# A change to a kernel

A Trainium2 kernel in raw Bass. Each change is traced through the code before it is run; then its result is given, and at the end why.

## The inputs

From the reference program:

~~~python
D_MODEL = 1024
BATCH = 1
SEQ = 512
DEPTH = 2
SSM_WIDTH = D_MODEL // 4
MLSTM_WIDTH = D_MODEL // 4
NSA_WIDTH = D_MODEL // 2
D_MIX = SSM_WIDTH + MLSTM_WIDTH + NSA_WIDTH
SSM_GROUP = 16
SSM_GROUPS = SSM_WIDTH // SSM_GROUP
SSM_STATE = 64
DT_MIN = 1e-3
DT_MAX = 1e-1
MLSTM_HEADS = 4
MLSTM_HEAD_DIM = MLSTM_WIDTH // MLSTM_HEADS
MLSTM_CHUNK = 128
MLSTM_CONV = 4
NSA_HEAD_DIM = 64
NSA_HEADS = NSA_WIDTH // NSA_HEAD_DIM
NSA_KV_GROUPS = 2
NSA_KV_WIDTH = NSA_KV_GROUPS * NSA_HEAD_DIM
CMP_BLOCK = 32
CMP_STRIDE = 16
CMP_HIDDEN = 256
SEL_BLOCK = 64
SEL_TOPN = 8
WINDOW = 256
Q_BLOCK = 128
FORCE_SCORE = 1e4
NEG_INF = -1e30
ROPE_THETA = 500000.0
ROPE_DIMS = NSA_HEAD_DIM // 4
D_FF = 4 * D_MODEL
EPS = 1e-6
D_IN = SSM_WIDTH + 4 * MLSTM_WIDTH + 2 * MLSTM_HEADS + NSA_WIDTH + 6 * NSA_KV_WIDTH + 3 * NSA_HEADS
kernel_name = 'hybrid_s5_mlstm_nsa_sandwich'
F32 = jnp.float32
~~~

The reference program's inputs, by name, type and shape:

~~~text
x: float32 [1, 512, 1024]
positions: int32 [1, 512]
ln_mix_pre: float32 [2, 1024]
ln_mix_post: float32 [2, 1024]
ln_mlp_pre: float32 [2, 1024]
ln_mlp_post: float32 [2, 1024]
w_in: float32 [2, 1024, 2592]
w_out: float32 [2, 1024, 1024]
ssm_lambda_re: float32 [2, 16, 64]
ssm_lambda_im: float32 [2, 16, 64]
ssm_b_re: float32 [2, 16, 64, 16]
ssm_b_im: float32 [2, 16, 64, 16]
ssm_c_re: float32 [2, 16, 16, 64]
ssm_c_im: float32 [2, 16, 16, 64]
ssm_d: float32 [2, 256]
ssm_log_dt: float32 [2, 16]
ssm_w_glu: float32 [2, 256, 256]
mlstm_conv: float32 [2, 4, 512]
mlstm_b_i: float32 [2, 4]
mlstm_b_f: float32 [2, 4]
cmp_pe_k: float32 [2, 32, 64]
cmp_w1_k: float32 [2, 2048, 256]
cmp_w2_k: float32 [2, 256, 64]
cmp_pe_v: float32 [2, 32, 64]
cmp_w1_v: float32 [2, 2048, 256]
cmp_w2_v: float32 [2, 256, 64]
gn_ssm: float32 [2, 256]
gn_mlstm: float32 [2, 256]
gn_nsa: float32 [2, 512]
mlp_w1: float32 [2, 1024, 4096]
mlp_w2: float32 [2, 4096, 1024]
~~~

## The kernel

This version passes the check below. Parts that the changes do not touch are left out, as marked.

~~~python
from contextlib import ExitStack
import concourse.bass as bass
from concourse import mybir
F32 = mybir.dt.float32
F32R = mybir.dt.float32r
I32 = mybir.dt.int32
ALU = mybir.AluOpType
ACT = mybir.ActivationFunctionType
AX = mybir.AxisListType.X
P = 128
DEPTH, D, T = 2, 1024, 512
NT = T // P
KD = D // P
SSM, MLS, NSA = D // 4, D // 4, D // 2
# ... lines 15 to 17 left out
MH, HD, KCONV = 4, 64, 4
NH, NGR = NSA // HD, 2
R = NH // NGR
CB, CS_, CHID = 32, 16, 256
NCMP = T // CS_ - CB // CS_ + 1
# ... lines 23 to 30 left out
ZV, ZO, ZI, ZFG, ZQ = 0, MLS, 2 * MLS, 2 * MLS + MH, 2 * MLS + 2 * MH
ZKC = ZQ + NSA
GW = NGR * HD
ZVC, ZKS, ZVS, ZKW, ZVW = (ZKC + n * GW for n in range(1, 6))
ZG = ZKC + 6 * GW
R_PRE, R_MLP, R_GN, R_D, R_CONV = 0, 8, 16, 24, 26
# ... lines 37 to 40 left out
NROW = R_DT + NJ
# ... lines 42 to 52 left out
COMPRESSED, SELECTED, WINDOW = range(3)
# ... lines 54 to 63 left out
def absolute(dve, out, x):
    return dve.scalar_tensor_tensor(out, x, -1.0, x, ALU.mult, ALU.max)
# ... lines 66 to 91 left out
def build(nc, t, out):
    ctx = ExitStack()
    with ctx:
        at = [nc.sbuf_base]
        place = {}
        def over(name, shape, under, dt=F32):
            return nc.alloc_sbuf_tensor_at(name, shape, dt, offset=place[under])
        def sb(name, shape, dt=F32):
            place[name] = at[0]
            size = 4
            for n in shape[1:]:
                size *= n
            size = (size + 31) // 32 * 32
            tensor = nc.alloc_sbuf_tensor_at(name, shape, dt, offset=at[0])
            at[0] += size
            return tensor
# ... lines 108 to 118 left out
        mask = sb("mask", [P, 512])
        wmask = sb("wmask", [P, 384])
        cmask = sb("cmask", [P, NT, 32])
# ... lines 122 to 130 left out
        sel = sb("sel", [MH, MH, P])
        sel2 = sb("sel2", [MH, 2, P])
        keep = sb("keep", [MH, T])
# ... lines 134 to 141 left out
        pcol = sb("pcol", [P, NROW])
        dt8 = sb("dt8", [NROW, 2])
        gateb = sb("gateb", [MH, 2])
        wglu = sb("wglu", [P, 2, SSM])
        w2c = sb("w2c", [P, 2, 2, HD])
# ... lines 147 to 152 left out
        su = sb("su", [P, 2, T])
        qkr = sb("qkr", [P, 4, KCONV - 1 + T])
        ytok = over("ytok", [P, NT, MLS + NSA], "fbuf")
        work = at[0]
        vr = sb("vr", [P, NJ, T])
        vi = over("vi", [P, NJ, T], "fbuf")
# ... lines 159 to 162 left out
        bTl = over("bTl", [P, 4, P], "bd", F32R)
        place["behind gpost"] = place["gpost"] + 2 * T * 4
        suh = over("suh", [P, 2, T], "gpost", F32R)
        sul = over("sul", [P, 2, T], "behind gpost", F32R)
        cb = sb("cb", [P, 2, 2, P])
        cT = sb("cT", [P, 2, 2, P])
        tmp = sb("tmp", [P, 4, T])
        s5_end = at[0]
        at[0] = work
        tang = sb("tang", [P, NJ, L + 1])
        tnum = sb("tnum", [P, NJ, L + 1])
        assert at[0] <= work + NJ * T * 4
        tred = over("tred", [P, NJ, L + 1], "fbuf")
        at[0] = work
        qk = sb("qk", [P, 4, T])
        wT = sb("wT", [P, MH, T])
        kw = sb("kw", [P, NT, MH, HD])
        va = sb("va", [P, NT, MH, HD + 1])
        nu = sb("nu", [P, NT, MH, HD + 1])
        so = sb("so", [P, NT, MLS])
        rows = over("rows", [MH, 8, T], "xl")
        msr = sb("msr", [MH, NT])
        colt = sb("colt", [P, 4, NT, MH])
        cst = sb("cst", [P, 2, HD + 1])
        dec = sb("dec", [P, 2, NT])
        mden = sb("mden", [P, 2, NT, MH])
        mtmp = sb("mtmp", [P, MH, HD + 1])
        mls_end = at[0]
        at[0] = work
        qa = over("qa", [P, NT, R, NGR, HD], "xh")
        flat = over("flat", [P, 2, CB // 2, NGR, NCMP], "wl")
        qh = sb("qh", [P, R, T], F32R)
# ... lines 195 to 201 stand in the diff
        place["behind ytok"] = place["fbuf"] + NT * (MLS + NSA) * 4
        hg = over("hg", [P, 4, NGR * NCMP], "behind ytok")
        place["behind rtmp"] = place["behind qa"] + 4 * NT * NH * ROT * 4
        gate = over("gate", [P, NT, 3 * NH], "behind rtmp")
        am = sb("am", [P, 4, 12])
        cf = sb("cf", [P, 2, 12])
        diag = over("diag", [P, 2, 3, R, P], "xl", F32R)
        place["behind diag"] = place["xl"] + 2 * 3 * R * P * 4
        kch = over("kch", [P, NGR, P], "behind diag", F32R)
        place["behind kch"] = place["behind diag"] + NGR * P * 4
        kcl = over("kcl", [P, NGR, P], "behind kch", F32R)
        pT = over("pT", [P, 4, R, P], "xh")
        prod = sb("prod", [P, 2, R, 3, HD])
        junkz = over("junkz", [P, 512], "z")
        gsq = over("gsq", [P, NT, MLS + NSA], "z")
# ... lines 217 to 219 left out
        fh = sb("fh", [P, FF // 2 // P, T], F32R)
        fl = sb("fl", [P, FF // 2 // P, T], F32R)
        act_t = sb("act_t", [P, 2, T])
        sq_t = sb("sq_t", [P, 2, T])
        mlp_end = at[0]
        ps = [ctx.enter_context(nc.psum_tensor(f"ps{n}", [P, 512], F32)) for n in range(8)]
# ... lines 226 to 229 left out
            return made, range(numbers[0], numbers[0] + len(numbers))
        once, _ = sems("x_landed pool_made rope_ready rope_trig setup_steps stored")
        s, layer_sems = sems("""
            rows_landed params_landed raw_landed0 raw_landed1 raw_landed2 raw_landed3 raw_landed4 raw_landed5
            w_hi w_lo w_used whole_used evacuated f_sum f_gain
            act_steps dve_steps cols_turned cols_ready ssq msq rms normed turned x_hi x_lo h_new
# ... lines 236 to 242 stand in the diff
            g_sq g_ms g_rt g_y""")
        raw_landed = [s[f"raw_landed{n}"] for n in range(NRAW)]
        def chain(engine, semaphore):
            count = [0]
            def link(instruction):
                count[0] += 1
                instruction.then_inc(semaphore, 1)
                engine.wait_ge(semaphore, count[0])
            return link
        wmaskT_f = over("wmaskT_f", [P, 3, P], "z")
        cmaskT_f = over("cmaskT_f", [P, NT, P], "su")
        with nc.Block() as block:
# ... lines 255 to 261 left out
            def _(pool):
                link = chain(pool, once["pool_made"])
# ... lines 264 to 266 left out
                for tile, value in ((ident, 0.0), (mask, 0.0), (wmask, 0.0), (cmask, 0.0), (cvalid, 1.0), (nident, 0.0),
# ... lines 268 to 275 left out
                keep_where(mask[:, 384:512], [[-1, P]], 0, 1, NEG)
                keep_where(wmask[:, 256:384], [[-1, P]], 0, 1, NEG)
                keep_where(wmask[:, 0:128], [[1, P]], -1, -1, NEG)
                keep_where(cmask[:], [[P, NT], [-CS_, 32]], 1 - CB, 1, NEG)
# ... lines 280 to 284 left out
                keep_where(cmaskT_f[:], [[0, NT], [0, P]], NCMP - 1, -1, NEG)
# ... lines 286 to 288 left out
                keep_where(sel[:], [[-1, MH], [0, P]], 0, 1, 1.0, ALU.not_equal)
# ... lines 290 to 295 left out
            def _(dve):
# ... lines 297 to 312 left out
                absolute(dve, cosr[:], sinr[:]).then_inc(once["rope_ready"], 1)
# ... lines 314 to 319 left out
        with nc.Fori(0, DEPTH) as layer:
            with nc.Block() as block:
# ... lines 322 to 360 left out
                N_VA = 4 + 1 + 2 * NT + 2
                @block.sync
                def _(sp):
                    def load(tile, src, slow=False, landed="params_landed"):
                        params.append(sp.dma_start(tile, src, allow_slow_non_contiguous=slow).then_inc(s[landed], 16))
                    def load_unit(n):
                        src, kind, width = units[n]
# ... lines 368 to 373 left out
                    for row, src in (
                        (R_PRE, t["ln_mix_pre"][layer].rearrange("(k p) -> k p", p=P)),
                        (R_MLP, t["ln_mlp_pre"][layer].rearrange("(k p) -> k p", p=P)),
                        (R_GN, t["gn_ssm"][layer].rearrange("(k p) -> k p", p=P)),
                        (R_GN + 2, t["gn_mlstm"][layer].rearrange("(k p) -> k p", p=P)),
                        (R_GN + 4, t["gn_nsa"][layer].rearrange("(k p) -> k p", p=P)),
                        (R_D, t["ssm_d"][layer].rearrange("(k p) -> k p", p=P)),
                        (R_CONV, t["mlstm_conv"][layer].rearrange("k (c p) -> (k c) p", p=P)),
# ... lines 382 to 394 left out
                    load(gateb[:, 0:1], t["mlstm_b_i"][layer].unsqueeze(1), True)
                    load(gateb[:, 1:2], t["mlstm_b_f"][layer].unsqueeze(1), True)
                    load(wglu[:], t["ssm_w_glu"][layer].rearrange("(c p) n -> p c n", p=P))
                    load(w2c[:, 0], t["cmp_w2_k"][layer].rearrange("(c p) n -> p c n", p=P))
                    load(w2c[:, 1], t["cmp_w2_v"][layer].rearrange("(c p) n -> p c n", p=P))
# ... lines 400 to 409 left out
                def _(pool):
                    def split_low(k):
                        pool.wait_ge(s["w_hi"], k + 1)
                        n = splits[k]
                        width = units[n][2]
                        pool.tensor_tensor(wl[:, k % NSPLIT, 0:width], unit_tile(n), wh[:, k % NSPLIT, 0:width].bitcast(F32),
                                           ALU.subtract).then_inc(s["w_lo"], 1)
                    pool.memset(qkr[:, :, 0:KCONV - 1], 0.0).then_inc(s["m_pad"], 1)
# ... lines 418 to 423 stand in the diff
                    for i in range(NT):
# ... lines 425 to 439 stand in the diff
                        slot = v % 2
                        pool.wait_ge(s["n_max"], R * (v + 1))
                        if v >= 2:
                            pool.wait_ge(s["n_shifted"], att_end[v - 2])
                        for kind in (COMPRESSED, WINDOW):
                            shift = am[:, v % 4].rearrange("p (r k) -> p k r", k=3)[:, kind].unsqueeze(2)
                            pool.tensor_tensor(diag[:, slot, kind], nident[:].unsqueeze(1).to_broadcast([P, R, P]),
                                               shift.to_broadcast([P, R, P]), ALU.mult).then_inc(s["n_diag_rest"], 1)
                    def summed(v):
                        i, g = tile_of[v], v % NGR
                        to = ytok[:, i, MLS + g * R * HD:MLS + (g + 1) * R * HD].rearrange("p (r d) -> p r d", r=R)
                        pool.wait_ge(s["n_o"], v + 1)
                        pool.tensor_tensor(to, prod[:, v % 2, :, 0], prod[:, v % 2, :, 1], ALU.add).then_inc(s["n_y"], 1)
                        pool.wait_ge(s["n_y"], 2 * v + 1)
                        pool.tensor_tensor(to, to, prod[:, v % 2, :, 2], ALU.add).then_inc(s["n_y"], 1)
# ... lines 455 to 472 left out
                def _(act):
                    link = chain(act, s["act_steps"])
                    def split_high(k):
                        n = splits[k]
                        width = units[n][2]
# ... lines 478 to 480 left out
                        act.activation(wh[:, k % NSPLIT, 0:width], unit_tile(n), ACT.Copy).then_inc(s["w_hi"], 1)
# ... lines 482 to 498 left out
                    def square(src, into, squares=junk):
                        if squared[0]:
                            act.wait_ge(s["ssq"], squared[0])
                        act.activation(squares[:, 0:src.shape[-1]], src, ACT.Square, accum_out=into).then_inc(s["ssq"], 1)
# ... lines 503 to 512 left out
                    def turned_high(first, gains, count0):
                        for k in range(KD):
                            act.wait_ge(s["turned"], first + k + 1)
                            act.activation(xh[:, k], ps[k][:], ACT.Identity, scale=pcol[:, gains + k:gains + k + 1]).then_inc(
                                s["x_hi"], 1)
                    def take_in(b):
                        for n in range(in_banks[b]):
# ... lines 520 to 523 left out
                            if b == 0 and n < 2:
                                act.activation(su[:, n], ps[n][:], ACT.Copy)
                                last = act.activation(suh[:, n], ps[n][:], ACT.Copy)
                            elif b < 2:
                                last = act.activation(qkr[:, 2 * b + n % 2, KCONV - 1:], ps[n][:], ACT.Copy)
# ... lines 529 to 537 left out
                    def s5_dt():
                        act.activation(small[:, S_DT], pcol[:, R_DT:R_DT + NJ], ACT.Exp).then_inc(s["s5_dt"], 1)
# ... lines 540 to 556 left out
                    for n in range(2):
                        act.wait_ge(s["s5_ypre"], n + 1)
                        act.activation(tmp[:, 2 + n], tmp[:, n], ACT.Gelu_apprx_tanh).then_inc(s["s5_gelu"], 1)
                    for n in range(2):
                        act.wait_ge(s["s5_glu"], n + 1)
                        act.activation(tmp[:, n], ps[6 + n][:], ACT.Sigmoid).then_inc(s["s5_sig"], 1)
                    for n in range(2):
                        act.wait_ge(s["s5_ms"], n + 1)
                        act.activation(tmp[:, n], ps[4 + n][:], ACT.Sqrt, bias=consts[:, 1:2]).then_inc(s["s5_rt"], 1)
                    for n in range(4):
                        act.wait_ge(s["m_conv"], n + 1)
                        act.activation(qk[:, n], qk[:, n], ACT.Silu).then_inc(s["m_qk"], 1)
                    act.activation(so[:], z[:, :, ZO:ZO + MLS], ACT.Sigmoid).then_inc(s["m_so"], 1)
                    act.activation(gate[:], z[:, :, ZG:ZG + 3 * NH], ACT.Sigmoid).then_inc(s["n_gate"], 1)
                    act.wait_ge(s["m_fx"], 1)
                    link(act.activation(rows[:, 6], rows[:, 6], ACT.Exp, scale=-1.0))
                    act.activation(rows[:, 6], rows[:, 6], ACT.Ln, bias=1.0).then_inc(s["m_ln"], 1)
                    act.wait_ge(s["m_rows"], 1)
                    act.activation(rows[:, 5:8], rows[:, 5:8], ACT.Exp).then_inc(s["m_exp"], 1)
                    for n in range(4):
                        act.wait_ge(s["whole_used"], len(wholes))
                        act.activation(hg[:, n], ps[6][:, n * NGR * NCMP:(n + 1) * NGR * NCMP], ACT.Gelu_apprx_tanh).then_inc(s["n_hid"], 1)
                    act.wait_ge(s["n_rope"], 2)
                    for i in range(NT):
                        act.activation(qa[:, i].rearrange("p r g d -> p g r d"),
                                       z[:, i, ZQ:ZQ + NSA].rearrange("p (g r d) -> p g r d", g=NGR, r=R),
                                       ACT.Copy).then_inc(s["n_qa"], 1)
                    for head in range(MH):
                        act.wait_ge(s["m_arg"], head + 1)
                        act.activation(wT[:, head], wT[:, head], ACT.Exp).then_inc(s["m_w"], 1)
                    for r in range(R):
                        act.wait_ge(s["n_qT"], r + 1)
# ... lines 589 to 601 stand in the diff
                    last.then_inc(s["n_kch"], 1)
                    def head_squares(v):
                        act.wait_ge(s["n_y"], 2 * (v + 1))
                        act.activation(gsq[:, tile_of[v]], ytok[:, tile_of[v]], ACT.Square).then_inc(s["g_sq"], 1)
                    for k in range(N_IN, N_IN + NSPLIT - 1):
                        split_high(k)
# ... lines 608 to 618 left out
                    for k in range(2):
                        act.activation(xh[:, k], su[:, k], ACT.Copy).then_inc(s["x_hi"], 1)
                    for k in range(2, KD):
                        act.wait_ge(s["turned"], KD + k - 1)
                        act.activation(xh[:, k], ps[k][:], ACT.Identity, scale=pcol[:, R_GN + k:R_GN + k + 1]).then_inc(
# ... lines 624 to 672 left out
                def _(dve):
# ... lines 674 to 677 left out
                    def root_mean(n):
# ... lines 679 to 681 left out
                        dve.tensor_scalar(stat[:, 1, :], stat[:, 0, :], 1.0 / D, EPS, ALU.mult, ALU.add).then_inc(s["msq"], 1)
# ... lines 683 to 693 left out
                    def post_norm(n, which):
                        root_mean(n)
                        for i in range(NT):
                            if which:
                                dve.wait_ge(s["f_gain"], NT + i + 1)
                            dve.scalar_tensor_tensor(h[:, i], fbuf[:, i], stat[:, 1, i:i + 1], h[:, i], ALU.mult,
                                                     ALU.add).then_inc(s["h_new"], 1)
# ... lines 701 to 704 left out
                    dve.tensor_copy(prow[R_DT:R_DT + NJ, :].rearrange("j (g p) -> j g p", g=2),
                                    dt8[R_DT:R_DT + NJ, :].unsqueeze(2).to_broadcast([NJ, 2, NP_])).then_inc(s["cols_turned"], 1)
                    dve.wait_ge(s["cols_turned"], 2)
                    dve.tensor_copy(pcol[:], ps[7][:, 0:NROW]).then_inc(s["cols_ready"], 1)
# ... lines 709 to 715 left out
                    absolute(dve, sm_(S_ABS), sm_(S_R)).then_inc(s["s5_ang"], 1)
# ... lines 717 to 727 left out
                    absolute(dve, tang[:], tred[:]).then_inc(s["s5_phase"], 1)
# ... lines 729 to 777 left out
                    for j in range(NJ):
# ... lines 779 to 784 left out
                        tt(by_chunk(tmp[:, 3]), re_, sin_, ALU.mult).then_inc(s["s5_rot"], 1)
# ... lines 786 to 789 left out
                    for c in range(NT):
                        for j in range(NJ):
                            decay = sm_(S_MAG)[:, j:j + 1].to_broadcast([P, L])
                            for v, start in ((vr, S_IRE), (vi, S_IIM)):
                                part = v[:, j, c * L:(c + 1) * L]
                                last = dve.tensor_tensor_scan(part, decay, part,
                                                              sm_(start)[:, j:j + 1] if c else 0.0, ALU.mult, ALU.add)
                        link(last)
                        if c < NT - 1:
# ... lines 799 to 804 left out
                            link(tt(sm_(S_IIM), sm_(S_T2), sm_(S_T3), ALU.add))
                    for j in range(NJ):
                        cos_, sin_ = cos_sin(j)
                        re_, im_ = by_chunk(vr[:, j]), by_chunk(vi[:, j])
                        tt(by_chunk(tmp[:, 0]), re_, cos_, ALU.mult)
                        tt(by_chunk(tmp[:, 1]), im_, sin_, ALU.mult)
                        tt(by_chunk(tmp[:, 2]), im_, cos_, ALU.mult)
                        link(tt(by_chunk(tmp[:, 3]), re_, sin_, ALU.mult))
                        link(tt(vr[:, j], tmp[:, 0], tmp[:, 1], ALU.subtract))
                        tt(vi[:, j], tmp[:, 2], tmp[:, 3], ALU.add).then_inc(s["s5_x"], 1)
                        dve.wait_ge(s["s5_x"], j + 1)
                    dve.wait_ge(s["s5_x"], NJ)
                    def rope(x, heads):
# ... lines 818 to 820 left out
                        cos_, sin_ = (v[:].unsqueeze(2).to_broadcast(shape) for v in (cosr, sinr))
# ... lines 822 to 827 left out
                        return tt(x2, ts[2], ts[3], ALU.add)
                    dve.wait_ge(s["bank_out"], sum(in_banks))
                    rope(z[:, :, ZKC:ZKC + GW].rearrange("p i (a d) -> p i a d", d=HD), NGR).then_inc(s["n_rope"], 1)
                    dve.wait_ge(s["n_rope"], 1)
                    for n in range(2):
                        dve.wait_ge(s["s5_y"], n + 1)
                        dve.scalar_tensor_tensor(tmp[:, n], su[:, n], pcol[:, R_D + n:R_D + n + 1], ps[4 + n][:], ALU.mult,
                                                 ALU.add).then_inc(s["s5_ypre"], 1)
                    for kv, pe_row in ((0, R_PEK), (1, R_PEV)):
                        dve.wait_ge(s["n_kT"], 1 + kv)
                        for g in range(NGR):
                            src = ps[2 + kv][g * HD:(g + 1) * HD, :].rearrange("p (m q) -> p q m", q=CS_)
                            for q in range(2):
                                to = slice(q * HD, (q + 1) * HD)
                                for half in range(2):
                                    js = slice(half * 8, half * 8 + 8)
                                    last = tt(flat[to, kv, js, g, :], src[:, q::2, half:half + NCMP],
                                              pcol[to, pe_row + half * 8:pe_row + half * 8 + 8].unsqueeze(2).to_broadcast(
                                                  [HD, 8, NCMP]), ALU.add)
                        last.then_inc(s["n_flat"], 1)
                    for n in range(2):
                        dve.wait_ge(s["s5_sig"], n + 1)
                        link(tt(su[:, n], tmp[:, 2 + n], tmp[:, n], ALU.mult))
                        tt(tmp[:, n], su[:, n], su[:, n], ALU.mult).then_inc(s["s5_sq"], 1)
                    for n in range(2):
                        dve.wait_ge(s["s5_rt"], n + 1)
# ... lines 854 to 868 stand in the diff
                    absolute(dve, rows[:, 6], rows[:, 5]).then_inc(s["m_fx"], 1)
                    dve.wait_ge(s["bank_out"], sum(in_banks))
                    link(rope(z[:, :, ZQ:ZQ + NSA].rearrange("p i (a d) -> p i a d", d=HD), NH))
                    for a in (ZKS, ZKW):
                        last = rope(z[:, :, a:a + GW].rearrange("p i (a d) -> p i a d", d=HD), NGR)
                        if a != ZKW:
                            link(last)
                    last.then_inc(s["n_rope"], 1)
                    dve.wait_ge(s["m_ln"], 1)
                    link(dve.scalar_tensor_tensor(rows[:, 1], rows[:, 5], 0.0, rows[:, 6], ALU.min, ALU.subtract))
                    dve.tensor_tensor_scan(rows[:, 2], keep[:], rows[:, 1], 0.0, ALU.mult, ALU.add)
                    link(dve.tensor_tensor_scan(rows[:, 3], rows[:, 1], rows[:, 0], 0.0, ALU.add, ALU.max))
                    tt(rows[:, 4], rows[:, 2], rows[:, 3], ALU.subtract)
                    tt(rows[:, 0], rows[:, 0], rows[:, 2], ALU.subtract)
                    dve.memset(msr[:, 0:1], 0.0)
                    link(dve.tensor_copy(msr[:, 1:NT], rows[:, 3, L - 1:T - 1:L]))
                    crow = [MH, NT, L]
                    tt(by_chunk(rows[:, 5]), by_chunk(rows[:, 4]), msr[:].unsqueeze(2).to_broadcast(crow), ALU.add)
                    tt(by_chunk(rows[:, 6]), by_chunk(rows[:, 0]),
                       by_chunk(rows[:, 4])[:, :, L - 1:L].to_broadcast(crow), ALU.add)
                    dve.tensor_scalar(rows[:, 7], rows[:, 3], -1.0, None, ALU.mult).then_inc(s["m_rows"], 1)
                    dve.wait_ge(s["m_colT"], 1)
                    dve.tensor_copy(dec[:], ps[3][:, 0:2 * NT].rearrange("p (a c) -> p a c", a=2))
                    link(dve.tensor_copy(colt[:], ps[2][:, 0:4 * NT * MH].rearrange("p (a c n) -> p a c n", a=4, c=NT)))
                    dve.tensor_scalar(colt[:, 2], colt[:, 2], HD ** -0.5, None, ALU.mult).then_inc(s["m_cols"], 1)
                    dve.wait_ge(s["m_cols"], 1)
                    for head in range(MH):
                        dve.wait_ge(s["m_bc"], head + 1)
                        for c in range(NT):
                            span = slice(c * L, (c + 1) * L)
                            last = dve.scalar_tensor_tensor(wT[:, head, span], ps[4 + head][:, span],
                                                            colt[:, 0, c, head:head + 1], maskT[:], ALU.add, ALU.add)
                        last.then_inc(s["m_arg"], 1)
                    for n in range(2):
                        dve.wait_ge(s["m_kT"], n + 1)
                        tt(kw[:, :, 2 * n:2 * n + 2], ps[n][:].rearrange("p (c a d) -> p c a d", c=NT, a=2),
                           colt[:, 2, :, 2 * n:2 * n + 2].unsqueeze(3).to_broadcast([P, NT, 2, HD]), ALU.mult).then_inc(s["m_kw"], 1)
                    for head in range(MH):
                        dve.wait_ge(s["m_s"], head + 1)
                        dve.wait_ge(s["m_w"], head + 1)
                        dve.scalar_tensor_tensor(wT[:, head], ps[4 + head][:], HD ** -0.5, wT[:, head], ALU.mult,
                                                 ALU.mult).then_inc(s["m_p"], 1)
                    W1 = HD + 1
                    for c in range(NT):
                        dve.wait_ge(s["m_chunk"], c + 1)
                        if c == 0:
                            dve.tensor_copy(cst[:], ps[2][:, 0:2 * W1].rearrange("p (a d) -> p a d", a=2)).then_inc(s["m_state"], 1)
                            dve.tensor_copy(nu[:, 0], ps[0][:, 0:MH * W1].rearrange("p (n d) -> p n d", n=MH)).then_inc(s["m_nu"], 1)
                            continue
                        if c < NT - 1:
                            dve.wait_ge(s["m_state"], 2 * c - 1)
                            for a in range(2):
                                dve.scalar_tensor_tensor(cst[:, a], cst[:, a], dec[:, a, c:c + 1], ps[2][:, a * W1:(a + 1) * W1],
                                                         ALU.mult, ALU.add).then_inc(s["m_state"], 1)
                        for odd in range(2):
                            link(tt(mtmp[:, odd::2], ps[1 + 2 * odd][:, 0:2 * W1].rearrange("p (n d) -> p n d", n=2),
                                    colt[:, 1, c, odd::2].unsqueeze(2).to_broadcast([P, 2, W1]), ALU.mult))
                        tt(nu[:, c], mtmp[:], ps[0][:, 0:MH * W1].rearrange("p (n d) -> p n d", n=MH), ALU.add).then_inc(
                            s["m_nu"], 1)
                    dve.wait_ge(s["m_nu"], NT)
                    link(absolute(dve, mden[:, 0], nu[:, :, :, HD]))
                    link(tt(mden[:, 0], mden[:, 0], colt[:, 3], ALU.max))
                    link(dve.reciprocal(mden[:, 1], mden[:, 0]))
                    dve.wait_ge(s["m_so"], 1)
                    for i in range(NT):
                        yt = ytok[:, i, 0:MLS].rearrange("p (n d) -> p n d", n=MH)
                        link(tt(yt, nu[:, i, :, 0:HD], mden[:, 1, i].unsqueeze(2).to_broadcast([P, MH, HD]), ALU.mult))
                    for i in range(NT):
                        last = tt(ytok[:, i, 0:MLS], ytok[:, i, 0:MLS], so[:, i], ALU.mult)
                    last.then_inc(s["m_out"], 1)
# ... lines 939 to 944 stand in the diff
                            rows_ = slice(g * HD, (g + 1) * HD)
                            last = tt(ksl[rows_, n, g], ps[5 + n][rows_, :], ksh[rows_, n, g].bitcast(F32), ALU.subtract)
                        last.then_inc(s["n_k"], 1)
                    dve.wait_ge(s["n_kch"], 1)
# ... lines 949 to 969 stand in the diff
                        last.then_inc(s["n_max"], 1)
                    def diagonals(v):
                        slot = v % 2
                        if v >= 2:
                            dve.wait_ge(s["n_shifted"], att_end[v - 2])
                        dve.wait_ge(s["n_max"], R * (v + 1))
                        shift = am[:, v % 4].rearrange("p (r k) -> p k r", k=3)[:, SELECTED].unsqueeze(2)
                        tt(diag[:, slot, SELECTED], nident[:].unsqueeze(1).to_broadcast([P, R, P]),
                           shift.to_broadcast([P, R, P]), ALU.mult).then_inc(s["n_diag"], 1)
                    def gated(v):
# ... lines 980 to 987 left out
                        link(tt(cf[:, slot], cf[:, slot], gate[:, i, 3 * R * g:3 * R * (g + 1)], ALU.mult))
                        if i == 0:
                            for r in range(R):
                                one = cf[:, slot, 3 * r + COMPRESSED:3 * r + COMPRESSED + 1]
                                last = tt(one, one, cvalid[:], ALU.mult)
                            link(last)
                        for n in range(2):
                            last = tt(prod[:, slot, 2 * n:2 * n + 2].rearrange("p r k d -> p (r k) d"), o[n][:, :, 0:HD],
                                      cf[:, slot, 6 * n:6 * n + 6].unsqueeze(2).to_broadcast([P, 6, HD]), ALU.mult)
# ... lines 997 to 1007 left out
                    heads = MH + NH
                    for n, i in enumerate(tile_of[::NGR]):
                        dve.wait_ge(s["g_sq"], n + 1)
                        last = dve.tensor_reduce(gst[:, 2, i], gsq[:, i].rearrange("p (n d) -> p n d", d=HD), AX, ALU.add)
                    link(last)
                    dve.tensor_scalar(gst[:, 0], gst[:, 2], 1.0 / HD, EPS, ALU.mult, ALU.add).then_inc(s["g_ms"], 1)
                    dve.wait_ge(s["g_rt"], 1)
                    link(dve.reciprocal(gst[:, 2], gst[:, 1]))
                    for i in tile_of[::NGR]:
                        yt = ytok[:, i].rearrange("p (n d) -> p n d", d=HD)
                        tt(yt, yt, gst[:, 2, i].unsqueeze(2).to_broadcast([P, heads, HD]), ALU.mult).then_inc(s["g_y"], 1)
                    for k in range(2):
                        dve.wait_ge(s["x_hi"], KD + k + 1)
                        tt(xl[:, k], su[:, k], xh[:, k].bitcast(F32), ALU.subtract).then_inc(s["x_lo"], 1)
# ... lines 1022 to 1048 left out
                    for half in range(2):
                        b = B_DOWN[1] + half
                        dve.wait_ge(s["w_used"], blocks[b][0] + blocks[b][1])
                        for i in range(NT):
                            into = fbuf[:, i, 512 * half:512 * half + 512]
                            tt(into, into, ps[4 * (b % 2) + i][:], ALU.add).then_inc(s["f_sum"], 1)
                    post_norm(3, 1)
                @block.tensor
                def _(pe):
                    def product(b, inputs=None, between=()):
                        first, deep, on_features, width = blocks[b]
# ... lines 1060 to 1154 left out
                    last.then_inc(s["m_gateT"], 1)
# ... lines 1156 to 1159 left out
                    pe.wait_ge(s["n_rope"], 1)
                    keys_turned(2, ZKC)
                    keys_turned(3, ZVC)
                    pe.wait_ge(s["s5_gelu"], 2)
                    for m in range(2):
                        for c in range(2):
                            last = pe.matmul(ps[6 + m][:], wglu[:, c, m * P:(m + 1) * P], tmp[:, 2 + c], start=c == 0, stop=c == 1)
                        last.then_inc(s["s5_glu"], 1)
                    for m in range(2):
                        pe.wait_ge(s["s5_sq"], m + 1)
                        pe.matmul(ps[4 + m][:], bones[:], tmp[:, m], start=True, stop=True).then_inc(s["s5_ms"], 1)
                    pe.wait_ge(s["s5_sig"], 2)
                    pe.wait_ge(s["n_flat"], 2)
                    for k, n in enumerate(wholes):
                        kv, j0 = k // (len(wholes) // 2), 2 * (k % (len(wholes) // 2))
                        pe.wait_ge(raw_landed[n % NRAW], 16 * (n // NRAW + 1))
                        for jj in range(2):
                            for c in range(2):
                                col = (2 * kv + c) * NGR * NCMP
                                last = pe.matmul(ps[6][:, col:col + NGR * NCMP],
# ... lines 1180 to 1184 left out
                    pe.wait_ge(s["m_exp"], 1)
                    for a, row in enumerate((0, 5, 6, 7)):
                        for c in range(NT):
                            col = (a * NT + c) * MH
                            pe.transpose(ps[2][:, col:col + MH], rows[:, row, c * L:(c + 1) * L], ident[0:MH, 0:MH])
                    for a in range(2):
                        last = pe.matmul(ps[3][:, a * NT:(a + 1) * NT], sel2[:, a], rows[:, 5, L - 1:T:L], start=True, stop=True)
                    last.then_inc(s["m_colT"], 1)
                    pe.wait_ge(s["s5_rt"], 2)
                    pe.wait_ge(s["n_hid"], 4)
                    for head in range(MH):
                        pe.matmul(ps[4 + head][:], sel[:, head], rows[:, 4], start=True, stop=True).then_inc(s["m_bc"], 1)
                    pe.wait_ge(s["m_qk"], 4)
                    for n in range(2):
                        for c in range(NT):
                            last = pe.transpose(ps[n][:, c * L:(c + 1) * L], qk[:, 2 + n, c * L:(c + 1) * L], ident[:])
                        last.then_inc(s["m_kT"], 1)
                    for head in range(MH):
                        pe.wait_ge(s["m_arg"], head + 1)
                        rows_ = slice(HD * (head % 2), HD * (head % 2) + HD)
                        for c in range(NT):
                            span = slice(c * L, (c + 1) * L)
                            last = pe.matmul(ps[4 + head][:, span], qk[rows_, 2 + head // 2, span], qk[rows_, head // 2, span],
                                             start=True, stop=True)
                        last.then_inc(s["m_s"], 1)
                    W1 = HD + 1
                    pe.wait_ge(s["m_kw"], 2)
                    pe.wait_ge(s["m_va"], 1 + NT)
                    pe.wait_ge(s["m_cols"], 1)
                    for c in range(NT):
                        span = slice(c * L, (c + 1) * L)
# ... lines 1216 to 1218 left out
                        for head in range(MH):
                            if c == 0:
                                pe.wait_ge(s["m_p"], head + 1)
                            rows_ = slice(HD * (head % 2), HD * (head % 2) + HD)
                            cols = slice(head * W1, (head + 1) * W1)
                            last = pe.matmul(ps[0][:, cols], wT[:, head, span], va[:, c, head], start=True, stop=True)
                            if c:
                                cols = slice(head // 2 * W1, (head // 2 + 1) * W1)
                                last = pe.matmul(ps[1 + 2 * (head % 2)][:, cols], qk[rows_, head // 2, span],
                                                 cst[rows_, head // 2], start=True, stop=True)
                            if c < NT - 1:
                                a = head // 2
                                last = pe.matmul(ps[2][rows_, a * W1:(a + 1) * W1], kw[:, c, head], va[:, c, head], start=True,
                                                 stop=True)
# ... lines 1233 to 1238 stand in the diff
                                pe.wait_ge(s["n_qa"], i + 1)
                            last = pe.transpose(ps[r][:, i * P:(i + 1) * P], qa[:, i, r].rearrange("p g d -> p (g d)"), ident[:])
# ... lines 1241 to 1266 stand in the diff
                        i, g, slot = tile_of[v], v % NGR, v % 2
                        cols = slice(tile * P, (tile + 1) * P)
                        if kind == SELECTED:
                            pe.wait_ge(s["n_diag"], v + 1)
                        else:
                            pe.wait_ge(s["n_diag_rest"], 2 * v + (1 if kind == COMPRESSED else 2))
                        if n >= 4:
                            pe.wait_ge(s["n_exp"], n - 3)
                        bank = ps[2 + n % 4][:].rearrange("p (r q) -> p r q", r=R)
                        if kind == COMPRESSED:
                            kh, kl = kch[:, g], kcl[:, g]
                        else:
                            kh, kl = (x[:, kind - SELECTED, g, cols] for x in (ksh, ksl))
                        q_high, q_low = (x[:, :, i * P:(i + 1) * P] for x in (qh, ql))
                        pe.matmul(bank, kh, q_high, start=True, stop=False)
                        pe.matmul(bank, kh, q_low, start=False, stop=False)
                        pe.matmul(bank, kl, q_high, start=False, stop=False)
                        msk = None
                        if kind == COMPRESSED:
# ... lines 1286 to 1288 left out
                        elif kind == WINDOW and tile == i - WIN // P:
                            msk = wmaskT[:, 0]
                        if msk is not None:
                            pe.matmul(bank, identr[:], msk.unsqueeze(1).to_broadcast([P, R, P]), start=False, stop=False)
                        pe.matmul(bank, onesr[:], diag[:, slot, kind], start=False, stop=True).then_inc(
                            s["n_shifted"], 1)
                    def values(n):
# ... lines 1296 to 1302 left out
                        val = vca[:, g] if kind == COMPRESSED else vsw[:, kind - SELECTED, tile, g]
# ... lines 1304 to 1309 left out
                    pe.wait_ge(s["n_va"], N_VA)
# ... lines 1311 to 1359 left out
~~~

## The check

Each version is built for the chip and then run in the instruction-level simulator with its race detector on. The run must end, and the outputs must be finite and agree with the reference within bounds. A version can fail by a data race, a semaphore race, a deadlock, NaN or inf, wrong values, a read of memory that it has not written, or a refusal by the build. The simulator fills memory that was never written with NaN and refuses most reads of bytes that still belong to an earlier tile. The race detector takes semaphore waits and drains, with what follows from them, as order. Queue order serves between TensorE's matmuls and transposes, except in the row-tile case below; on another engine it does not order a compute instruction's write after an earlier compute instruction's read, whatever the distance. It also counts as data races, when nothing orders them, two engines on one PSUM bank and 32-partition quadrant, reads included; two matmuls from different row tiles of one tiling mode into one bank and quadrant; and two Pool instructions in which different Q7 cores both read or both write the same 16 partitions, the cores being counted from each operand's start partition. A wait on an engine's compute instruction covers its earlier compute instructions. Most reads of SBUF or PSUM bytes last written under another tensor's name are refused, padding included.

## Change 1, to the kernel above

~~~diff
--- before.py
+++ after.py
@@ -195,7 +195,8 @@
         ql = sb("ql", [P, R, T], F32R)
         ksh = over("ksh", [P, 2, NGR, T], "qkr", F32R)
         ksl = sb("ksl", [P, 2, NGR, T], F32R)
-        vsw = sb("vsw", [P, 2, NT, NGR, HD + 1])
+        place["behind mlstm"] = mls_end
+        vsw = over("vsw", [P, 2, NT, NGR, HD + 1], "behind mlstm")
         vca = sb("vca", [P, NGR, HD + 1])
         place["behind qa"] = place["xh"] + NT * NSA * 4
         rtmp = over("rtmp", [P, 4, NT * NH * ROT], "behind qa")
@@ -236,7 +237,7 @@
             f_relu f_sq f_hi f_lo
             gains_landed bank_done bank_out s5_dt s5_ang s5_trig s5_phase s5_table s5_nat s5_natT s5_mats s5_bu s5_rot s5_x s5_y
             s5_ypre s5_gelu s5_glu s5_sig s5_sq s5_ms s5_rt
-            m_pad m_conv m_qk m_gateT m_fx m_ln m_rows m_exp m_colT m_bc m_cols m_arg m_w m_s m_p m_kT m_kw
+            m_pad conv_steps m_conv m_qk m_gateT m_fx m_ln m_rows m_exp m_colT m_bc m_cols m_arg m_w m_s m_p m_kT m_kw
             m_va n_va m_chunk m_state m_nu m_so m_out
             n_rope n_qa n_qT n_q n_ql n_kT n_kh n_k n_flat n_hid n_kcT n_kch n_kc n_gate
             n_score n_max n_diag n_diag_rest n_shifted n_exp n_av n_o n_y
@@ -418,6 +419,15 @@
                     for k in range(N_IN):
                         split_low(k)
                     pool.wait_ge(s["s5_ypre"], 2)
+                    conv_link = chain(pool, s["conv_steps"])
+                    for n in range(4):
+                        tap = lambda k: pcol[:, R_CONV + 4 * k + n:R_CONV + 4 * k + n + 1]
+                        conv_link(pool.tensor_scalar(qk[:, n], qkr[:, n, 0:T], tap(0), None, ALU.mult))
+                        for k in range(1, KCONV):
+                            last = pool.scalar_tensor_tensor(qk[:, n], qkr[:, n, k:k + T], tap(k), qk[:, n], ALU.mult, ALU.add)
+                            if k < KCONV - 1:
+                                conv_link(last)
+                        last.then_inc(s["m_conv"], 1)
                     pool.wait_ge(s["bank_out"], sum(in_banks))
                     pool.memset(va[:], 1.0).then_inc(s["m_va"], 1)
                     pool.wait_ge(s["m_va"], 1)
@@ -425,15 +435,17 @@
                         pool.tensor_copy(va[:, i, :, 0:HD], z[:, i, ZV:ZV + MLS].rearrange("p (h d) -> p h d", h=MH)).then_inc(
                             s["m_va"], 1)
                     pool_link = chain(pool, s["n_va"])
-                    pool.wait_ge(s["n_rope"], 2)
-                    pool.wait_ge(s["m_out"], 1)
-                    for keys in (ksh, ksl, kch, kcl):
-                        pool_link(pool.memset(keys[:].bitcast(F32), 0.0))
+                    pool.wait_ge(s["m_conv"], 4)
+                    pool_link(pool.memset(ksh[:].bitcast(F32), 0.0))
+                    pool.wait_ge(s["m_fx"], 1)
                     pool_link(pool.memset(vsw[:], 1.0))
                     for n, a in enumerate((ZVS, ZVW)):
                         for i in range(NT):
                             pool_link(pool.tensor_copy(vsw[:, n, i, :, 0:HD],
                                                        z[:, i, a:a + GW].rearrange("p (g d) -> p g d", g=NGR)))
+                    pool.wait_ge(s["m_out"], 1)
+                    for keys in (kch, kcl, ksl):
+                        pool_link(pool.memset(keys[:].bitcast(F32), 0.0))
                     pool_link(pool.memset(vca[:], 0.0))
                     pool_link(pool.memset(vca[0:NCMP, :, HD:HD + 1], 1.0))
                     def diagonals(v):
@@ -589,13 +601,13 @@
                         act.activation(qh[:, r], ps[r][:], ACT.Copy).then_inc(s["n_q"], 1)
                     for n in range(2):
                         act.wait_ge(s["n_kT"], n + 3)
-                        act.wait_ge(s["n_va"], 4)
+                        act.wait_ge(s["n_va"], 1)
                         for g in range(NGR):
                             rows_ = slice(g * HD, (g + 1) * HD)
                             last = act.activation(ksh[rows_, n, g], ps[5 + n][rows_, :], ACT.Copy)
                         last.then_inc(s["n_kh"], 1)
                     act.wait_ge(s["n_kcT"], 1)
-                    act.wait_ge(s["n_va"], N_VA)
+                    act.wait_ge(s["n_va"], N_VA - 3)
                     for g in range(NGR):
                         rows_ = slice(g * HD, (g + 1) * HD)
                         last = act.activation(kch[rows_, g, 0:NCMP], ps[7][rows_, 0:NCMP], ACT.Copy)
@@ -854,15 +866,6 @@
                         link(dve.reciprocal(tmp[:, 2 + n], tmp[:, n]))
                         link(dve.scalar_tensor_tensor(su[:, n], su[:, n], pcol[:, R_GN + n:R_GN + n + 1], tmp[:, 2 + n],
                                                       ALU.mult, ALU.mult))
-                    dve.wait_ge(s["m_pad"], 1)
-                    for n in range(4):
-                        tap = lambda k: pcol[:, R_CONV + 4 * k + n:R_CONV + 4 * k + n + 1]
-                        link(dve.tensor_scalar(qk[:, n], qkr[:, n, 0:T], tap(0), None, ALU.mult))
-                        for k in range(1, KCONV):
-                            last = dve.scalar_tensor_tensor(qk[:, n], qkr[:, n, k:k + T], tap(k), qk[:, n], ALU.mult, ALU.add)
-                            if k < KCONV - 1:
-                                link(last)
-                        last.then_inc(s["m_conv"], 1)
                     dve.wait_ge(s["m_gateT"], 1)
                     link(dve.tensor_scalar(rows[:, 0], ps[0][0:MH, :], gateb[:, 0:1], None, ALU.add))
                     link(dve.tensor_scalar(rows[:, 5], ps[1][0:MH, :], gateb[:, 1:2], None, ALU.add))
@@ -939,6 +942,7 @@
                     for r in range(R):
                         dve.wait_ge(s["n_q"], r + 1)
                         tt(ql[:, r], ps[r][:], qh[:, r].bitcast(F32), ALU.subtract).then_inc(s["n_ql"], 1)
+                    dve.wait_ge(s["n_va"], N_VA - 2)
                     for n in range(2):
                         dve.wait_ge(s["n_kh"], n + 1)
                         for g in range(NGR):
@@ -949,21 +953,22 @@
                     for g in range(NGR):
                         rows_ = slice(g * HD, (g + 1) * HD)
                         tt(kcl[rows_, g, 0:NCMP], ps[7][rows_, 0:NCMP], kch[rows_, g, 0:NCMP].bitcast(F32), ALU.subtract)
-                    dve.tensor_copy(vca[0:NCMP, :, 0:HD], ps[2][0:NCMP, 0:GW].rearrange(
+                    dve.tensor_copy(vca[0:NCMP, :, 0:HD], ps[4][0:NCMP, 0:GW].rearrange(
                         "p (g d) -> p g d", g=NGR)).then_inc(s["n_kc"], 1)
                     dve.wait_ge(s["n_gate"], 1)
                     def maxima(v, r):
                         i, slot = tile_of[v], v % 4
                         width = (i + 1) * P
+                        bank = 0 if v else 2 * r
                         if v >= 4 and r == 0:
                             dve.wait_ge(s["n_diag_rest"], 2 * (v - 3))
                             dve.wait_ge(s["n_diag"], v - 3)
                         n_win = min(i + 1, WIN // P + 1)
                         dve.wait_ge(s["n_score"], R * v + r + 1)
                         for kind, scores_, msk in (
-                            (COMPRESSED, ps[1][:, 384:384 + NCMP], cmask[:, i, 0:NCMP]),
-                            (WINDOW, ps[1][:, 0:n_win * P], wmask[:, 384 - n_win * P:384]),
-                            (SELECTED, ps[0][:, 0:width], mask[:, 512 - width:512]),
+                            (COMPRESSED, ps[bank + 1][:, 384:384 + NCMP], cmask[:, i, 0:NCMP]),
+                            (WINDOW, ps[bank + 1][:, 0:n_win * P], wmask[:, 384 - n_win * P:384]),
+                            (SELECTED, ps[bank][:, 0:width], mask[:, 512 - width:512]),
                         ):
                             last = dve.tensor_tensor_reduce(scores_, scores_, msk, 1.0, 3 * NEG,
                                                             ALU.add, ALU.max, am[:, slot, 3 * r + kind:3 * r + kind + 1])
@@ -1233,6 +1238,14 @@
                         last.then_inc(s["m_chunk"], 1)
                     pe.wait_ge(s["n_rope"], 2)
                     pe.wait_ge(s["m_nu"], NT)
+                    for g in range(NGR):
+                        blocks_ = slice(g * NCMP, (g + 1) * NCMP)
+                        for c in range(2):
+                            pe.matmul(ps[7][g * HD:(g + 1) * HD, 0:NCMP], w2c[:, 0, c], hg[:, c, blocks_], start=c == 0, stop=c == 1)
+                        for c in range(2):
+                            last = pe.matmul(ps[4][0:NCMP, g * HD:(g + 1) * HD], hg[:, 2 + c, blocks_], w2c[:, 1, c],
+                                             start=c == 0, stop=c == 1)
+                    last.then_inc(s["n_kcT"], 1)
                     for r in range(R):
                         for i in range(NT):
                             if r == 0:
@@ -1241,26 +1254,19 @@
                         last.then_inc(s["n_qT"], 1)
                     keys_turned(5, ZKS)
                     keys_turned(6, ZKW)
+                    pe.wait_ge(s["n_kc"], 1)
                     pe.wait_ge(s["n_k"], 2)
-                    for g in range(NGR):
-                        blocks_ = slice(g * NCMP, (g + 1) * NCMP)
-                        for c in range(2):
-                            pe.matmul(ps[7][g * HD:(g + 1) * HD, 0:NCMP], w2c[:, 0, c], hg[:, c, blocks_], start=c == 0, stop=c == 1)
-                        for c in range(2):
-                            last = pe.matmul(ps[2][0:NCMP, g * HD:(g + 1) * HD], hg[:, 2 + c, blocks_], w2c[:, 1, c],
-                                             start=c == 0, stop=c == 1)
-                    last.then_inc(s["n_kcT"], 1)
-                    pe.wait_ge(s["n_kc"], 1)
                     def scores(v, r):
                         i, g = tile_of[v], v % NGR
                         n_win = min(i + 1, WIN // P + 1)
-                        if v or r:
+                        bank = 0 if v else 2 * r
+                        if v:
                             pe.wait_ge(s["n_max"], R * v + r)
                         q = qh[:, r, i * P:(i + 1) * P]
-                        pe.matmul(ps[0][:, 0:(i + 1) * P], q, ksh[:, 0, g, 0:(i + 1) * P], start=True, stop=True)
-                        pe.matmul(ps[1][:, 0:n_win * P], q, ksh[:, 1, g, (i + 1 - n_win) * P:(i + 1) * P], start=True,
+                        pe.matmul(ps[bank][:, 0:(i + 1) * P], q, ksh[:, 0, g, 0:(i + 1) * P], start=True, stop=True)
+                        pe.matmul(ps[bank + 1][:, 0:n_win * P], q, ksh[:, 1, g, (i + 1 - n_win) * P:(i + 1) * P], start=True,
                                   stop=True)
-                        pe.matmul(ps[1][:, 384:384 + 32], q, kch[:, g, 0:32], start=True, stop=True).then_inc(
+                        pe.matmul(ps[bank + 1][:, 384:384 + 32], q, kch[:, g, 0:32], start=True, stop=True).then_inc(
                             s["n_score"], 1)
                     def shifted(n):
                         v, kind, tile = att[n]
~~~

### Trace

**Step 1. Inventory.**
- Placement: `vsw` moves from the running allocation to `mls_end`. `vca`, `am`, `cf` and `prod` slide down.
- Semaphores: `conv_steps` is added.
- Pool: the convolution (`qkr` → `qk`, `m_conv`) arrives after `s5_ypre`. The fills under `n_va` are reordered to `ksh`, `vsw`, copies, `kch`, `kcl`, `ksl`, `vca`. The `n_rope` wait goes, waits on `m_conv` and `m_fx` come in, and `m_out` moves later.
- Act: the `n_va` waits go from 4 to 1 and from `N_VA` to `N_VA - 3`.
- DVE: the convolution and the `m_pad` wait are removed, and a wait `n_va >= N_VA - 2` is added. The source for `vca` is now `ps[4]`, and `maxima` uses `bank = 0 if v else 2 * r`.
- PE: the compressed products are hoisted, with `ps[2]` replaced by `ps[4]`. `n_kc` is waited before `n_k`. `scores` uses the new banks and waits only if `v`.

**Step 2. Placement, in bytes from `work`.** Mlstm side: `qk` 0–8192, `wT` –16384, `kw` –20480, `va` –24640, `nu` –28800, `so` –32896, `msr` –32928, `colt` –33184, `cst` –33728, `dec` –33760, `mden` –33888, `mtmp` –34944. So `vsw` is 34944–39104. Attention side: `qh` –8192, `ql` –16384, `ksl` –24576, `vca` –25120, `am` –25312, `cf` –25408, `prod` –31552. `vsw` overlaps neither list. The peak likely does not grow, though line 217 onward is left out.

**Step 3. Does the early `vsw` fill hit `tmp`?** Lines 159 to 162 are left out, so the end of the S5 area is unknown. `tmp` is last read by DVE in the linked normalisation of `su`, which precedes `absolute(dve, rows[:, 6], rows[:, 5])` with `m_fx`. Pool waits `m_fx >= 1` before the memset, and that covers either layout. The copies read columns `ZVS` and `ZVW`, which rope never writes, and `bank_out` was waited earlier.

**Step 4. Pool convolution.** Operands are SBUF fp32 from partition 0, the taps are `[P, 1]`, and PSUM is not touched. The Trainium skill does not say whether Pool takes `scalar_tensor_tensor`; that leaves a small build risk.

For n=0, `tensor_scalar` gives `conv_steps` 1, k=1 gives 2, k=2 gives 3, and k=3 gives `m_conv` 1. For n=3 the chain ends at 12 and `m_conv` at 4. Each in-place read of `qk[:, n]` follows a wait on the previous write.

`qk` lies on the first half of `vr`. DVE waited `s5_y` before `s5_ypre`, so PE's reads of `vr` come before `s5_ypre >= 2`.

**Step 5. Who orders the pad memset, now that nobody waits `m_pad`?** Pool's memset of `qkr[:, :, 0:KCONV - 1]` precedes its `w_lo` increments. DVE passes `bank_out >= sum(in_banks)` before `s5_ypre`. The banks presumably depend on PE consuming `wl`; those PE lines are left out. If so, a wait on a later Pool instruction covers the memset. Act's writes of `qkr` come under `bank_out` as well. The page "GPSIMD Engine Reference" warns that consecutive Pool instructions are no barrier between cores, but here each core reads only its own partitions.

**Step 6. `ksh` over `qkr`.** Pool waits `m_conv >= 4` and then memsets `ksh`; the only printed readers of `qkr` are those convolution instructions. Act waits `n_va >= 1`, which is exactly that memset, before writing `ksh`.

**Step 7. The `n_va` count.** `ksh` 1; `vsw` memset 2; eight copies 3 to 10; `kch` 11; `kcl` 12; `ksl` 13; `vca` zero 14; `vca` ones 15. `N_VA = 4 + 1 + 8 + 2 = 15`, so the total agrees.
- Act before `kch`: `N_VA - 3` = 12, so `kch` is filled.
- DVE before `ksl`: `N_VA - 2` = 13, so `ksl` is filled.
- DVE on `kcl`: 12 is below 13, so it is filled.
- DVE on `vca`: this needs 14 for the zero fill. Which wait supplies it?

**Step 8. Following `vca`.** DVE's path is `dve.wait_ge(s["n_q"], r + 1)`, `n_va >= 13`, `n_kh`, `n_kch`, the two `kcl` subtractions, then `dve.tensor_copy(vca[0:NCMP, :, 0:HD], ps[4][0:NCMP, 0:GW]...)`.

`n_kch` comes from Act, whose waits there are `n_kcT >= 1` and `n_va >= 12`. `n_kcT` comes from PE after `m_nu` and `n_rope`, with no printed `n_va` count involved. Before the change Act waited `N_VA` = 15, and that passed to DVE through `n_kch`.

Now nothing on the path depends on increment 14. Pool starts `pool.memset(vca[:], 0.0)` once it sees 13 itself, and 13 is also DVE's release. The two writes to partitions 0–30, columns 0–63 of both groups are therefore unordered. PE's `pe.wait_ge(s["n_va"], N_VA)` comes later and orders only the reader. If the memset landed last, `vca` would hold zeros. The ones memset touches only column `HD`, so it does not meet the copy.

**Step 9. Hoisted products.** PE writes `ps[7]` and `ps[4]` after `m_nu >= 4`. The last readers of those banks were DVE's `m_p` instructions, and PE waited `m_p` up to 4 at c=0. `hg` is ready by `n_hid >= 4`. In `ps[4]`, group g=1's start clears bits after group g=0 is complete, and the columns are disjoint, so no sum is lost. `qT` goes to banks 0–3 and the keys to 5 and 6, so 4 and 7 stay intact until `n_kc`.

**Step 10. Score banks.** For v=0, r=0..3 use 0/1, 2/3, 4/5 and 6/7. PE holds `n_kc >= 1` (banks 4 and 7 read) and `n_k >= 2` (5 and 6 read by DVE, after Act's `n_kh`). DVE's `n_ql` work on 0–3 is earlier in its queue. For v=1, r=0 the wait is `n_max >= 4`, for r=3 it is 7, and for v=7, r=3 it is 31; all use banks 0/1. The first shifted product in `ps[2]` needs a diagonal, which waits `n_max >= 4`, so the borrowed banks are free.

**Step 11. Slid tensors and cycles.** `vca` now lies on the tail of `va` and on `nu`. Pool's fill follows `m_out`, which covers DVE's reads of `nu` and, through `m_nu`, PE's of `va`. `prod` and `am` are written by DVE after `n_va >= 13`, itself after `m_out`. No cycle shows: Pool waits `m_conv`, `m_fx`, `m_out`; DVE reaches `m_out` without needing `n_va`; PE's `n_kc` needs DVE, which needs 13 from Pool.

**Step 12. Weighing.** One missing edge stands out: Pool's zero memset of `vca` (increment 14) against DVE's copy into `vca`, released at 13. It is absent on every schedule, so the race detector should report it whatever the timing. Build refusal of the Pool `scalar_tensor_tensor` is a lesser possibility. The forecast is a data race on `vca`.

Verdict before the run: it fails with a data race (chance of passing: 5 in 100).

### Result

The version was refused by the build.

~~~text
ValueError: I-1652: Engine Pool is invalid for TensorScalarPtr instruction. Must be DVE. A scalar_tensor_tensor runs only on the Vector engine (DVE), and the compiler refuses the program. Use nc.vector.scalar_tensor_tensor
  line 1363, in kernel: build(nc, tensors, out)
  line 410, in build: @block.gpsimd
  line 427, in _: last = pool.scalar_tensor_tensor(qk[:, n], qkr[:, n, k:k + T], tap(k), qk[:, n], ALU.mult, ALU.add)
~~~

## Trying a fix

The build refuses `last = pool.scalar_tensor_tensor(qk[:, n], qkr[:, n, k:k + T], tap(k), qk[:, n], ALU.mult, ALU.add)`, which the change moved from DVE to Pool; the message allows that instruction only on DVE. Step 4 held this as a small risk. The `tensor_scalar` for tap 0 stands before it and raised nothing. A repair keeps the convolution on Pool, so each later tap needs a product, a wait and an add. The product needs 2048 bytes: `wT[:, n]` lies on the second half of `vr` and is free after `s5_ypre`. DVE first writes `wT` after `m_ln`, which Act signals after `m_conv >= 4`. Step 8's race remains: DVE copies into `vca` at count 13, the zero memset is 14. DVE's wait becomes `N_VA`, 15, as Act's wait supplied before the change.

~~~diff
--- before.py
+++ after.py
@@ -425,5 +425,6 @@
                         conv_link(pool.tensor_scalar(qk[:, n], qkr[:, n, 0:T], tap(0), None, ALU.mult))
                         for k in range(1, KCONV):
-                            last = pool.scalar_tensor_tensor(qk[:, n], qkr[:, n, k:k + T], tap(k), qk[:, n], ALU.mult, ALU.add)
+                            conv_link(pool.tensor_scalar(wT[:, n], qkr[:, n, k:k + T], tap(k), None, ALU.mult))
+                            last = pool.tensor_tensor(qk[:, n], qk[:, n], wT[:, n], ALU.add)
                             if k < KCONV - 1:
                                 conv_link(last)
@@ -943,5 +944,5 @@
                         dve.wait_ge(s["n_q"], r + 1)
                         tt(ql[:, r], ps[r][:], qh[:, r].bitcast(F32), ALU.subtract).then_inc(s["n_ql"], 1)
-                    dve.wait_ge(s["n_va"], N_VA - 2)
+                    dve.wait_ge(s["n_va"], N_VA)
                     for n in range(2):
                         dve.wait_ge(s["n_kh"], n + 1)
~~~

Pool then issues only `tensor_scalar` and `tensor_tensor`. Per n, `conv_steps` rises by six: tap 0, three products and two adds, 24 in all, while `m_conv` still ends at 4. Every product waits for the add that read `wT[:, n]` before it. DVE's wait for 15 closes the `vca` race without a cycle, because Pool's fills need only `m_out`. The remaining risk is the left-out placement and weight lines, and the unwaited `m_pad`. Chance of passing: 83 in 100.

The patched version failed with a data race.

~~~text
RaceCondition: Single-core race (core 0)
WRITE(so_115) without proper synchronization with prior op READ(tmp_106) which is DVE instruction #301, but this WRITE is only synchronized with DVE instructions through #300.
Prior Instruction I-3639 : DVE Reciprocal wait:S[s5_rt]>=1 out=[dt.float32@tmp_106_set+1024:[[2048, 128], [1, 512]]] in=[dt.float32@tmp_106_set:[[2048, 128], [1, 512]]]  update:S[dve_steps]++1
Current Instruction I-2351 : ACT Activation out=[dt.float32@so_115_set:[[1024, 128], [1, 1024]]] in=[dt.float32@z_91_set+256:[[7296, 128], [1824, 4], [1, 256]], 0, 1, 0] func=ActivationFunctionType.Sigmoid  update:S[m_so]++1
~~~

### A second try, on top of the first

The build refusal is gone; a race that it hid now shows. Act's Sigmoid into `so` is unordered against DVE's `dve.reciprocal(tmp[:, 2 + n], tmp[:, n])`, instruction 301; the write is ordered only through 300. `tmp` and `so` share bytes under `work`. Before the change DVE signalled `m_conv` after normalising `su`, so Act's `m_conv` waits also covered `tmp`. Now Pool signals `m_conv` after only `s5_ypre >= 2`. A repair can give Act a DVE count that follows both normalisations. `m_fx` does, being signalled later in DVE's queue, and Act already waits for it two lines below. Moving that wait above both Sigmoids also restores the order for `gate`. The Silu work touches only `qk`, bytes 0 to 8192, within the freed `vr`.

~~~diff
--- before.py
+++ after.py
@@ -580,7 +580,7 @@
                         act.wait_ge(s["m_conv"], n + 1)
                         act.activation(qk[:, n], qk[:, n], ACT.Silu).then_inc(s["m_qk"], 1)
+                    act.wait_ge(s["m_fx"], 1)
                     act.activation(so[:], z[:, :, ZO:ZO + MLS], ACT.Sigmoid).then_inc(s["m_so"], 1)
                     act.activation(gate[:], z[:, :, ZG:ZG + 3 * NH], ACT.Sigmoid).then_inc(s["n_gate"], 1)
-                    act.wait_ge(s["m_fx"], 1)
                     link(act.activation(rows[:, 6], rows[:, 6], ACT.Exp, scale=-1.0))
                     act.activation(rows[:, 6], rows[:, 6], ACT.Ln, bias=1.0).then_inc(s["m_ln"], 1)
~~~

DVE's last linked read of `tmp` precedes `m_fx`, so `so` is written after it. No count changes. DVE reaches `m_fx` through `s5_rt` and `m_gateT`, neither of which needs `m_so` or `n_gate`, so no cycle arises. Pool's `vsw` fill already waits for `m_fx`, and `wT` stays inside `vr`. Another order that once came through DVE's `m_conv` could still be missing on a left-out line, which is the main risk. Chance of passing: 80 in 100.

The patched version passed the check.

The run confirms that both patches together pass; it was not made on a chip. They cure the refusal and the `so` race. Sigmoid gives up its start before `m_fx`. The `vca` wait was not tested alone; 14 would cover the zero fill. "Pool's fills need only `m_out`" is false: `m_conv` and `m_fx` are awaited too. "Pool then issues only" holds within the convolution. The extent of `vr` was a guess at left-out lines. That `gate` too had lost an order was not shown: the message names only `so`, and the lines that place `xh`, under `gate`, are left out.

## Why change 1 failed

The rule that decides the refusal comes from the build's message: this instruction form belongs to the Vector engine alone. Before the change the arithmetic stood as `dve.scalar_tensor_tensor`, so the instruction stood on the engine that takes it.

A second rule decides the race behind it. Where two tensors share bytes, the later tensor's write must be ordered after the last use of the earlier one. DVE's queue placed the convolution after the work on `tmp`, so one count carried both facts; Pool's count carries its own work and DVE's only up to `s5_ypre`, which comes before the normalisation.

On a chip. The build refuses this version, so no program exists and nothing reaches a chip.

The trace in hindsight. Step 4 visited the line but ranked an open question of the build below a race, although a refusal is met before any simulation. The printed code gave a warning: `scalar_tensor_tensor` is called only on `dve` there, while Pool's printed arithmetic is `tensor_tensor`. The patched version shows that Pool's `tensor_scalar` with a column operand passes as well.

The inventory in step 1 lists `m_conv` as moved, but the trace does not ask what else Act's wait on it had covered. Step 3 asks the right question about `tmp` for `vsw`; the same question for `so` finds the second fault.

Steps 7 and 8 reach a further likely fault, which no run showed alone. The patched version closes it by making DVE wait `N_VA`.

Step 5 closed the lost `m_pad` wait with "presumably", which is no proof. The patched version leaves that wait out and passes. The numbers of steps 2, 4 and 7 hold on recount.

To carry over. When a change moves arithmetic to another engine, check each instruction form on that engine before tracing semaphores: `scalar_tensor_tensor` is refused on Pool, while `tensor_scalar` and `tensor_tensor` pass in the forms used here. An engine rule that remains unknown is a possible refusal, and a refusal comes before any race. Then ask what each wait on the moved semaphore also covered in the old engine's queue.
